# A change to a kernel

A Trainium2 kernel in Tile. Each change is traced through the code before it is run; then its result is given, and at the end why.

## The inputs

From the reference program:

~~~python
D_MODEL = 1024
BATCH = 1
SEQ = 512
DEPTH = 1
HEAD_DIM = 64
N_HEADS_DSA = 8
N_HEADS_MOBA = 8
N_IDX_HEADS = 4
IDX_DIM = 64
DSA_TOPK = 256
MOBA_BLOCK = 256
MOBA_TOPK = 3
N_BUCKETS = 32
MAX_DISTANCE = 128
D_FF = 2816
Q_BLOCK = 128
MOBA_Q_CHUNK = 32
EPS = 1e-6
W_DSA = N_HEADS_DSA * HEAD_DIM
W_MOBA = N_HEADS_MOBA * HEAD_DIM
W_IDX_Q = N_IDX_HEADS * IDX_DIM
SPLIT_SIZES = (W_DSA, W_DSA, W_DSA, W_MOBA, W_MOBA, W_MOBA, W_IDX_Q, IDX_DIM, N_IDX_HEADS, 2 * D_MODEL)
SPLIT_POINTS = tuple(int(v) for v in np.cumsum(SPLIT_SIZES)[:-1])
D_IN = int(sum(SPLIT_SIZES))
kernel_name = 'hybrid_dsa_moba_gated_macaron'
_drawn_inputs = setup_inputs
def setup_inputs(seed: int = 0) -> dict:
    key = jax.random.key(seed)
    ks = jax.random.split(key, 20)
    f32 = jnp.float32
    L = DEPTH
    def dense(k, shape):
        return jax.random.normal(k, shape, f32) * (shape[-2] ** -0.5)
    def gain(k, shape):
        return 1.0 + 0.02 * jax.random.normal(k, shape, f32)
    return {
        'x': jax.random.normal(ks[0], (BATCH, SEQ, D_MODEL), f32),
        'ffn1_norm': gain(ks[1], (L, D_MODEL)),
        'ffn1_w_gu': dense(ks[2], (L, D_MODEL, 2 * D_FF)),
        'ffn1_w_down': dense(ks[3], (L, D_FF, D_MODEL)),
        'mix_norm': gain(ks[4], (L, D_MODEL)),
        'w_in': dense(ks[5], (L, D_MODEL, D_IN)),
        'b_gate': 0.1 * jax.random.normal(ks[6], (L, 2 * D_MODEL), f32),
        'q_norm_dsa': gain(ks[7], (L, HEAD_DIM)),
        'k_norm_dsa': gain(ks[8], (L, HEAD_DIM)),
        'q_norm_moba': gain(ks[9], (L, HEAD_DIM)),
        'k_norm_moba': gain(ks[10], (L, HEAD_DIM)),
        'w_branch_dsa': dense(ks[11], (L, W_DSA, D_MODEL)),
        'w_branch_moba': dense(ks[12], (L, W_MOBA, D_MODEL)),
        'w_out': dense(ks[13], (L, D_MODEL, D_MODEL)),
        'ffn2_norm': gain(ks[14], (L, D_MODEL)),
        'ffn2_w_gu': dense(ks[15], (L, D_MODEL, 2 * D_FF)),
        'ffn2_w_down': dense(ks[16], (L, D_FF, D_MODEL)),
        'rel_bias': 0.1 * jax.random.normal(ks[17], (N_BUCKETS, N_HEADS_DSA + N_HEADS_MOBA), f32),
    }
def setup_inputs(seed=0):
    import zlib
    import numpy as np
    out = dict(_drawn_inputs(seed))
    spreads = {}
    factors = {'ffn1_norm': 4.873,
     'mix_norm': 5.413,
     'b_gate': 8.0,
     'q_norm_dsa': 8.0,
     'k_norm_dsa': 8.0,
     'q_norm_moba': 8.0,
     'k_norm_moba': 8.0,
     'ffn2_norm': 7.302,
     'rel_bias': 5.91}
    for name, (base, spread) in spreads.items():
        noise = np.random.default_rng([zlib.crc32(name.encode()), seed]).standard_normal(out[name].shape)
        drawn = base * np.exp(spread * noise) if base else spread * noise
        out[name] = __import__('jax').numpy.asarray(drawn.astype(out[name].dtype))
    for name, factor in factors.items():
        out[name] = (out[name] * factor).astype(out[name].dtype)
    return out
~~~

## The kernel

This version passes the check below.

~~~python
import math
from contextlib import ExitStack
import numpy as np
import concourse.bass as bass
import concourse.tile as tile
from concourse import mybir
from concourse._compat import with_exitstack
from concourse.masks import make_identity
F32 = mybir.dt.float32
F32R = mybir.dt.float32r
AF = mybir.ActivationFunctionType
ALU = mybir.AluOpType
P = 128
S = 512
D = 1024
F = 2816
DH = 64
NB = 32
TOPK = 128
EPS = 1e-6
BIG = 1e30
NQ = S // P
KD = D // P
NF = F // P
TMPS, RAWS = 9, 2
AHEAD_A, AHEAD_B, GATES, GATES_B = 14, 14, 7, 3
PIN = (0, 20, 28, 31)
LAG = 11
SPIN = 10
HURRY = 200
EVERY = 2
C_QA, C_KA, C_VA, C_QB, C_KB, C_VB, C_QI, C_KI, C_G = 0, 512, 1024, 1536, 2048, 2560, 3072, 3328, 3396
U_QA, U_KA, U_QB, U_KB, U_QI, U_KI, U_G = 0, 4, 8, 12, 16, 18, 19
NOSYNC = mybir.DependencyInfo(mybir.DependencyClass.NoSync, mybir.DependencyReason.DATA)
def f32(ap):
    return ap.bitcast(F32)
@with_exitstack
def block_kernel(ctx, tc, x, gains, wgu1, wd1, w_in, w_v, wb_a, wb_b, w_out, wgu2, wd2, rel_bias, onehot, out):
    nc = tc.nc
    def pool(name, bufs=1, **kw):
        return ctx.enter_context(tc.tile_pool(name=name, bufs=bufs, **kw))
    cp = pool("const")
    sb = pool("sb")
    ps = pool("ps", space=bass.MemoryType.PSUM)
    dr = pool("dr", space=bass.MemoryType.DRAM)
    uid = [0]
    group = {"kind": None, "ops": [], "load": None}
    def table_op(kind, *a, **k):
        def after(prior, make):
            op = make()
            for x in prior:
                tc.add_manual_dep(op.ins, x.ins.name, NOSYNC, reason="table set")
            return op
        if group["kind"] != kind:
            prior, group["kind"], group["ops"], group["load"] = group["ops"][-16:], kind, [], None
            group["load"] = after(prior, lambda: nc.scalar.preload_act_table_set(kind))
        op = after([group["load"]], lambda: nc.scalar.activation(*a, **k))
        group["ops"].append(op)
        return op
    def sigmoid(*a, **k):
        table_op("sigmoid_and_others", *a, AF.Sigmoid, **k)
    def log_exp(out, src, fn, **k):
        table_op("natural_log_exp_and_others", out, src, fn, **k)
    ctx.enter_context(tc.manual_schedule(engines={mybir.EngineType.PE}))
    def T(tag, bufs, shape=(P, S), dt=F32, p=sb):
        uid[0] += 1
        return p.tile(list(shape), dt, tag=tag, name=f"{tag}{uid[0]}", bufs=bufs)
    def tmp(dt=F32):
        return T("tmp", TMPS, (P, S), dt)
    def mmps():
        return T("mm", 3, p=ps)
    def sps():
        return T("s", 2, p=ps)
    def tps():
        return T("pt", 2, p=ps)
    def wtiles(n):
        return (T(t, b, (P, 1024), dt)[:, 0:n] for t, b, dt in (("raw", RAWS, F32), ("whi", 3, F32R), ("wlo", 3, F32R)))
    def wsplit(raw, hi, lo, eng=nc.gpsimd):
        nc.scalar.activation(hi, raw, AF.Copy)
        eng.tensor_sub(lo, raw, f32(hi))
    def wunit(src):
        raw, hi, lo = wtiles(src.shape[1])
        nc.sync.dma_start(raw, src)
        wsplit(raw, hi, lo)
        return tuple(a.rearrange("p (k c) -> p k c", c=P) for a in (hi, lo))
    def mm3(pt, wh, wl, xh, xl, start, stop):
        nc.tensor.matmul(pt, wh, xh, start=start, stop=False)
        nc.tensor.matmul(pt, wh, xl, start=False, stop=False)
        nc.tensor.matmul(pt, wl, xh, start=False, stop=stop)
    def run(gen):
        for _ in gen:
            pass
    def together(gens):
        for _ in zip(*gens):
            pass
        for g in gens:
            run(g)
    def mmk(pt, w, xs):
        wh, wl = w
        n = wh.shape[1]
        for k in range(n):
            mm3(pt, wh[:, k, :], wl[:, k, :], xs[k][0], xs[k][1], k == 0, k == n - 1)
            yield
    def pair_a():
        return T("a", 16, (P, S), F32R), T("a", 16, (P, S), F32R)
    def split(dst, src):
        hi, lo = dst
        nc.scalar.activation(hi, src, AF.Copy)
        nc.vector.tensor_sub(lo, src, f32(hi))
        return dst
    HALF = (slice(0, DH), slice(DH, P))
    ident = cp.tile([P, P], F32, name="ident")
    make_identity(nc, ident)
    onesd = cp.tile([P, P], F32, name="onesd")
    nc.gpsimd.memset(onesd, 1.0 / D)
    bd = cp.tile([P, P], F32R, name="bd")
    nc.gpsimd.memset(f32(bd), 0.0)
    nc.gpsimd.memset(f32(bd)[0:DH, 0:DH], 1.0 / DH)
    nc.gpsimd.memset(f32(bd)[DH:P, DH:P], 1.0 / DH)
    idle = tmp()[:, 0:P]
    nc.vector.memset(idle, 0.0)
    warm = T("o", 1, p=ps)
    for _ in range(SPIN):
        nc.tensor.matmul(warm[:, 0:P], idle, idle, start=True, stop=True)
    G_N1, G_MIX, G_N2, G_BG, G_QA, G_KA, G_QB, G_KB = 0, 8, 16, 24, 40, 41, 42, 43
    gT = cp.tile([P, 44], F32, name="gT")
    nc.scalar.dma_start(gT, gains)
    epst = cp.tile([P, 1], F32, name="epst")
    nc.gpsimd.memset(epst, EPS)
    gqk = cp.tile([P, 4], F32, name="gqk")
    for i, f in enumerate((0.0625, -0.5, 0.0625, -0.5)):
        nc.gpsimd.tensor_scalar(gqk[:, i:i + 1], gT[:, G_QA + i:G_QA + i + 1], f, None, op0=ALU.mult)
    def blocks(a):
        return a.rearrange("p (t c) -> p t c", c=P)
    def rev(a):
        o = a[:, P - 1:P]
        return bass.AP(o.tensor, o.offset, [list(o.ap[0]), [P, NQ], [-1, P]])
    def gcol(i):
        return gT[:, i:i + 1]
    h = [cp.tile([P, S], F32, name=f"h{c}") for c in range(KD)]
    def scaled(c, g0, src):
        xh = T("x", 16, (P, S), F32R)
        xl = T("x", 16, (P, S), F32R)
        g = gcol(g0 + c)
        nc.scalar.activation(xh, src, AF.Copy, scale=g)
        nc.vector.scalar_tensor_tensor(xl, src, g, f32(xh), op0=ALU.mult, op1=ALU.subtract)
        return xh, xl
    def squares(c, ssum):
        if c == 0:
            nc.scalar.activation(ssum, h[c], AF.Square)
        else:
            sq = tmp()
            nc.scalar.activation(sq, h[c], AF.Square)
            nc.vector.tensor_add(ssum, ssum, sq)
    def norm_tile(c, g0, ssum):
        x2 = scaled(c, g0, h[c])
        squares(c, ssum)
        return x2
    def rsqrt_parts(v):
        y, b = tmp(), tmp()
        log_exp(y, v, AF.Ln, bias=epst)
        log_exp(y, y, AF.Exp, scale=-0.5)
        nc.scalar.activation(b, y, AF.Square)
        nc.vector.scalar_tensor_tensor(b, v, EPS, b, op0=ALU.add, op1=ALU.mult)
        return y, b
    def norm_r(ssum):
        p = tps()
        nc.tensor.matmul(p, onesd, ssum, start=True, stop=True)
        y, b = rsqrt_parts(p)
        r = T("R", 1)
        nc.vector.tensor_scalar(y, y, -0.5, None, op0=ALU.mult)
        nc.vector.scalar_tensor_tensor(r, b, -3.0, y, op0=ALU.add, op1=ALU.mult)
        return r
    PARTS = ((0, 8), (8, 8), (16, 6))
    whole, halves = (slice(0, S),), (slice(0, S // 2), slice(S // 2, S))
    def ffn(xs, wgu, wd, after, lead, halves=whole):
        tiles = []
        begun = [0]
        def start():
            f = begun[0]
            if f < NF:
                begun[0] += 1
                for pt, u in ((mmps(), f), (sps(), NF + f)):
                    tiles.append((pt, mmk(pt, wunit(wgu[u]), xs)))
        r = lead(tiles, start, begun)
        for f0, nf in PARTS:
            acts = []
            for f in range(f0, f0 + nf):
                if begun[0] <= f:
                    start()
                if f in hooks:
                    hooks.pop(f)()
                (pg, gg), (pu, gu) = tiles.pop(0), tiles.pop(0)
                run(gg)
                run(gu)
                g1, s, u1 = tmp(), tmp(), tmp()
                nc.vector.tensor_mul(g1, pg, r)
                sigmoid(s, g1)
                nc.vector.tensor_mul(u1, pu, r)
                nc.vector.tensor_mul(g1, g1, s)
                nc.vector.tensor_mul(u1, g1, u1)
                acts.append(split(pair_a(), u1))
            last = f0 + nf == NF
            for c in range(KD):
                w = wunit(wd[c][:, f0 * P:(f0 + nf) * P])
                for b in halves if last and c == KD - 1 else whole:
                    pd = mmps()[:, b]
                    run(mmk(pd, w, [[a[:, b] for a in x] for x in acts]))
                    nc.vector.scalar_tensor_tensor(h[c][:, b], pd, 0.5, h[c][:, b], op0=ALU.mult, op1=ALU.add)
                    if last:
                        after(c, b)
    xs1 = []
    ss1 = T("os", 1)
    def lead1(tiles, start, begun):
        ws = []
        for k in range(KD):
            nc.sync.dma_start(h[k], x[k * P:(k + 1) * P, :])
            if k % 2 == 0:
                pieces = [a.rearrange("p (k u c) -> p k u c", k=2, c=P) for a in wtiles(1024)]
            raw, hi, lo = (a[:, k % 2] for a in pieces)
            for i in range(2):
                nc.sync.dma_start(raw[:, 2 * i:2 * i + 2],
                                  wgu1[i * NF:i * NF + 2, :, k * P:(k + 1) * P].rearrange("u p c -> p u c"))
            ws.append((raw, hi, lo))
        pts = [f() for f in (mmps, mmps, sps, sps)]
        for k, (raw, hi, lo) in enumerate(ws):
            wsplit(raw, hi, lo, nc.vector)
            xs1.append(scaled(k, G_N1, h[k]))
            squares(k, ss1)
            if k == KD - 1:
                r = norm_r(ss1)
            for u, pt in enumerate(pts):
                mm3(pt, hi[:, u], lo[:, u], *xs1[k], k == 0, k == KD - 1)
        for u in (0, 2, 1, 3):
            tiles.append((pts[u], ()))
        begun[0] = 2
        start()
        return r
    tab = cp.tile([NB + 1, 16], F32, name="tab")
    nc.gpsimd.memset(tab, BIG)
    fd = dr.tile([16, 640], F32, name="fd")
    ohs = []
    def load_tables():
        nc.sync.dma_start(tab[0:NB, :], rel_bias)
        for i in range(2):
            ohs.append(tmp()[0:NB + 1, 0:320])
            nc.sync.dma_start(ohs[i], onehot[:, i * 320:(i + 1) * 320])
        nc.scalar.activation(tab[0:NB, :], tab[0:NB, :], AF.Copy, scale=-1.0)
    def make_tables():
        for i in range(2):
            p = tps()
            nc.tensor.matmul(p[0:16, 0:320], tab, ohs[i], start=True, stop=True)
            frev = tmp()[0:16, 0:320]
            nc.vector.tensor_copy(frev, p[0:16, 0:320])
            nc.sync.dma_start(fd[:, i * 320:(i + 1) * 320], frev)
    hooks = {4: load_tables, 6: make_tables}
    def bias_tile(hd):
        t = T("bias", 2)
        f0 = fd[hd:hd + 1, 0:S]
        nc.sync.dma_start(t, bass.AP(f0.tensor, f0.offset, [[1, P], [1, S]]))
        return t
    us = []
    ss2 = T("os", 1)
    ffn(xs1, wgu1, wd1, lambda c, b: us.append(norm_tile(c, G_MIX, ss2)), lead1)
    steps = [0]
    late = []
    def later(n, fn):
        late.append((steps[0] + n, fn))
    def tick():
        steps[0] += 1
        for x in [x for x in late if x[0] <= steps[0]]:
            late.remove(x)
            x[1]()
    def flush():
        while late:
            late.pop(0)[1]()
    def unit(src, xs, post):
        p = mmps()
        for _ in mmk(p, wunit(src), xs):
            tick()
            yield
        post(p)
    def proj(u, post):
        return unit(w_in[u], us, post)
    def ki_post(p):
        kx = tmp()
        nc.vector.tensor_mul(kx, p, r2)
        for b in HALF:
            nc.scalar.activation(ki[0][b, :], kx[0:DH, :], AF.Copy)
        for b in HALF:
            nc.vector.tensor_sub(ki[1][b, :], kx[0:DH, :], f32(ki[0])[0:DH, :])
        wx = tmp()
        nc.scalar.activation(blocks(wx)[DH:DH + 4], rev(kx)[DH:DH + 4], AF.Copy, scale=0.5)
        def tok():
            p = tps()
            for t in range(NQ):
                nc.tensor.transpose(p[:, t * 4:(t + 1) * 4], wx[DH:DH + 4, t * P:(t + 1) * P],
                                    ident[DH:DH + 4, DH:DH + 4])
            nc.vector.tensor_copy(wtok.rearrange("p t c -> p (t c)"), p[:, 0:16])
        later(9, tok)
    def qi_post(p):
        qx = tmp()
        nc.vector.tensor_mul(blocks(qx), rev(p), rev(r2))
        for e, b in enumerate(HALF):
            q = T("a", 16, (P, S), F32R)
            nc.scalar.activation(q[b, :], qx[b, :], AF.Copy)
            nc.vector.tensor_sub(q[HALF[1 - e], :], qx[b, :], f32(q)[b, :])
            qi.append(q)
    def qk_post(p, gain, isq, dst):
        q1 = tmp()
        nc.vector.tensor_mul(q1, p, r2)
        sq = tmp()
        sh, sl = tmp(F32R), tmp(F32R)
        nc.scalar.activation(sh, q1, AF.Square)
        nc.gpsimd.tensor_mul(sq, q1, q1)
        nc.gpsimd.tensor_sub(sl, sq, f32(sh))
        def norm():
            p2 = mmps()
            nc.tensor.matmul(p2, bd, sh, start=True, stop=False)
            nc.tensor.matmul(p2, bd, sl, start=False, stop=True)
            y, b = rsqrt_parts(p2)
            nc.vector.scalar_tensor_tensor(b, b, -3.0, y, op0=ALU.add, op1=ALU.mult)
            t = T("q" if isq else "k", 2, (P, 2, S), F32R)
            if isq:
                nc.vector.tensor_mul(blocks(y), rev(q1), rev(b))
                low = t
            else:
                nc.vector.tensor_mul(y, q1, b)
                low = T("kl", 2, (P, S), F32R)
            for e, h1 in enumerate(HALF):
                h2 = HALF[1 - e]
                g = gain[h1]
                nc.scalar.activation(t[h1, e, :], y[h1, :], AF.Copy, scale=g)
                if not isq:
                    nc.scalar.activation(t[h2, e, :], y[h1, :], AF.Copy, scale=g)
                nc.vector.scalar_tensor_tensor(t[h2, e, :] if isq else low[h1, :], y[h1, :], g, f32(t)[h1, e, :],
                                               op0=ALU.mult, op1=ALU.subtract)
            dst.extend([t] if isq else [t, low])
        later(LAG, norm)
    def v_units(br, j, dsts, bank=mmps):
        vs = []
        def post(t, p):
            for e, v in enumerate(vs):
                src = p[:, e * P:(e + 1) * P].rearrange("p (e d) -> p e d", e=2)
                nc.scalar.activation(v[:, t, :, 0, :], src, AF.Copy, scale=r2T[:, t:t + 1])
                nc.vector.scalar_tensor_tensor(v[:, t, :, 1, :], src, r2T[:, t:t + 1], f32(v)[:, t, :, 0, :],
                                               op0=ALU.mult, op1=ALU.subtract)
        ws = [wunit(w_v[4 * br + 2 * j + i]) for i in range(2)]
        wh, wl = ([a.rearrange("p k c -> p (k c)").rearrange("p (k c) -> p k c", k=4)[:, k] for a in w for k in range(4)]
                  for w in zip(*ws))
        for t in range(NQ):
            if t % 2 == 0:
                p = bank()
            o = p[:, (t % 2) * 256:(t % 2 + 1) * 256]
            b = slice(t * P, (t + 1) * P)
            for k in range(KD):
                mm3(o, us[k][0][:, b], us[k][1][:, b], wh[k], wl[k], k == 0, k == KD - 1)
                if k % 2:
                    tick()
                    yield
            if t == 1:
                vs.extend(T("v", 3, (P, NQ, 2, 2, DH), F32R) for _ in dsts)
                for v, dst in zip(vs, dsts):
                    dst.append(v.rearrange("p t e s d -> p t e (s d)"))
            if t % 2:
                post(t - 1, p[:, 0:256])
                post(t, o)
    def qk_units(br, pr, q, k):
        u = (U_QA, U_QB)[br] + pr
        g = 2 * br
        return [proj(u, lambda p: qk_post(p, gqk[:, g:g + 1], True, q)),
                proj(u + 4, lambda p: qk_post(p, gqk[:, g + 1:g + 2], False, k))]
    ki = [T("a", 16, (P, S), F32R) for _ in range(2)]
    qi = []
    wtok = cp.tile([P, NQ, 4], F32, name="wtok")
    WOFF = (0, 0, 256, 640)
    work = cp.tile([P, 1152], F32, name="work")
    def score(qt, hd):
        W = P * (qt + 1)
        acc = work[:, WOFF[qt]:WOFF[qt] + W]
        b = HALF[hd % 2]
        q = qi[hd][:, qt * P:(qt + 1) * P]
        p = sps()
        nc.tensor.matmul(p[:, 0:W], q, ki[0][:, 0:W], start=True, stop=False)
        nc.tensor.matmul(p[:, 0:W], q[b], ki[1][b, 0:W], start=False, stop=True)
        rl = tmp()
        with tc.high_priority(HURRY):
            nc.scalar.activation(rl[:, 0:W], p[:, 0:W], AF.Relu, scale=0.125)
        wc = wtok[:, qt, hd:hd + 1]
        if hd == 0:
            nc.vector.tensor_scalar(acc, rl[:, 0:W], wc, None, op0=ALU.mult)
        else:
            nc.vector.scalar_tensor_tensor(acc, rl[:, 0:W], wc, acc, op0=ALU.mult, op1=ALU.add)
        if hd == 3:
            dg = acc[:, qt * P:W]
            nc.gpsimd.affine_select(out=dg, in_=dg, pattern=[[-1, P]], compare_op=ALU.is_ge, fill=-3e38,
                                    base=P - 1, channel_multiplier=-1)
    def topk(qt):
        W = P * (qt + 1)
        acc = work[:, WOFF[qt]:WOFF[qt] + W]
        for i in range(TOPK // 8):
            m8 = T("m8", 4, (P, 8))
            op = nc.vector.max(out=m8, in_=acc)
            if i == 0:
                tc.add_manual_dep(op.ins, sums[PIN[qt]].ins.name, NOSYNC, reason="after the attention's own steps")
            nc.vector.match_replace(out=acc, in_to_replace=m8, in_values=acc, imm_value=-2e38)
        nc.vector.tensor_scalar(acc, acc, -2e38, BIG, op0=ALU.not_equal, op1=ALU.mult)
    PTW = 1664
    pts = [[cp.tile([P, PTW], F32R, name=f"pt{i}{j}") for j in range(2)] for i in range(2)]
    for i in range(2):
        for j in range(2):
            nc.gpsimd.memset(f32(pts[i][j])[:, 1408:1536], 0.0)
    sums = {}
    def attention(br, pairs, outs, extra):
        sel = br == 0
        bias, prob, tms, osum = {}, {}, {}, {}
        def table(hd):
            if hd < 8:
                bias[hd] = bias_tile(br * 8 + hd)
        def rows(qt):
            return T(f"l{qt}", 1, (P, P * (qt + 1)))
        def masks(i):
            if sel and i < 32 and i % 4:
                hd, qt = divmod(i, 4)
                W = P * (qt + 1)
                tms[i] = rows(qt)
                nc.gpsimd.tensor_add(tms[i], bias[hd][:, S - W:S], work[:, WOFF[qt]:WOFF[qt] + W])
        def logits(i):
            if i >= 32:
                return
            hd, qt = divmod(i, 4)
            if qt == 0:
                table(hd + 1)
            e = hd % 2
            b = HALF[e]
            (q,), (k, kl), _ = pairs[hd // 2]
            W = P * (qt + 1)
            N = max(W, 256)
            p = sps()
            qb = q[:, e, qt * P:(qt + 1) * P]
            nc.tensor.matmul(p[:, 0:N], qb, k[:, e, 0:N], start=True, stop=False)
            nc.tensor.matmul(p[:, 0:N], qb[b], kl[b, 0:N], start=False, stop=True)
            masks(i + 1)
            pe = tms.pop(i) if i in tms else rows(qt)
            st = T("st", 8, (P, 4))
            with tc.high_priority(HURRY):
                sums[i] = nc.vector.tensor_tensor_reduce(
                    out=pe, in0=p[:, 0:W], in1=pe if sel and qt else bias[hd][:, S - W:S],
                    scale=1.0, scalar=3e38, op0=ALU.add, op1=ALU.min, accum_out=st[:, 0:1])
                log_exp(pe, pe, AF.Exp, bias=st[:, 0:1], scale=-1.0, accum_out=st[:, 1:2])
                nc.vector.reciprocal(st[:, 2:3], st[:, 1:2])
                nc.vector.tensor_scalar(pe, pe, st[:, 2:3], None, op0=ALU.mult)
            prob[i] = pe
        def turn(i):
            hd, qt = divmod(i, 4)
            pe = prob.pop(i)
            pp = tps()
            for kt in range(qt + 1):
                nc.tensor.transpose(pp[:, kt * P:(kt + 1) * P], pe[:, kt * P:(kt + 1) * P], ident)
            def dst(a):
                o = a[:, qt * P + P - 1:qt * P + P]
                return bass.AP(o.tensor, o.offset, [list(o.ap[0]), [384, qt + 1], [-1, P]])
            src = pp[:, 0:(qt + 1) * P].rearrange("p (k c) -> p k c", c=P)
            pth, ptl = pts[hd % 2]
            nc.scalar.activation(dst(pth), src, AF.Copy)
            nc.vector.tensor_sub(dst(ptl), src, dst(f32(pth)))
        def values(hd):
            e = hd % 2
            v = pairs[hd // 2][2][0]
            pth, ptl = pts[hd % 2]
            po = T("o", 1, p=ps)
            for kt in range(NQ):
                q0 = min(kt, 2) * P
                c = 384 * kt + q0
                nc.tensor.matmul(po[:, q0:S], v[:, kt, e, :], pth[:, c:c + S - q0], start=kt == 0, stop=False)
                nc.tensor.matmul(po[:, q0:S], v[:, kt, e, :], ptl[:, c:c + S - q0], start=False, stop=kt == NQ - 1)
            if e == 0:
                osum[0] = T("os", 1)
            ot = tmp()
            with tc.high_priority(HURRY):
                nc.scalar.activation(ot[0:DH, :], po[DH:P, :], AF.Copy)
                nc.vector.tensor_add(osum[0][e * DH:(e + 1) * DH, :], po[0:DH, :], ot[0:DH, :])
            if e == 1:
                outs.append(split(pair_a(), osum[0]))
        table(0)
        logits(0)
        yield 2
        logits(1)
        yield 1
        for i in range(32):
            logits(i + 2)
            yield 1
            turn(i)
            yield 1
            if i % 4 == 1 and i > 4:
                values(i // 4 - 1)
            if extra and i % EVERY == 0:
                extra.pop(0)()
            yield 1
        yield 3
        values(7)
    def weave(att, filler, ahead):
        for _ in range(ahead):
            next(filler, None)
        for n in att:
            for _ in range(n):
                next(filler, None)
    def chain(units):
        for u in units:
            yield from u
    open_q = {}
    def gate(gi, keep):
        def post(p):
            if gi in (3, 4):
                g1 = T("kl", 2)
            elif gi in (5, 6) and gi < GATES:
                g1 = open_q.setdefault(0, T("q", 2, (P, 2, S)) if gi == 5 else None)[:, gi - 5, :]
            else:
                g1 = tmp()
            nc.vector.tensor_mul(g1, p, r2)
            keep[gi] = g1
        return proj(U_G + gi, post)
    def branch(wb, c, o, post):
        return unit(wb[c], o, post)
    def opened(gi):
        g1 = gates.pop(gi)
        sigmoid(g1, g1, bias=gcol(G_BG + gi))
        return g1
    moba, dsa = ([([], [], []) for _ in range(4)] for _ in range(2))
    def qk(br, pr):
        return qk_units(br, pr, *(dsa, moba)[br][pr][0:2])
    def vv(br, j, **kw):
        return v_units(br, j, [a[2] for a in (dsa, moba)[br][2 * j:2 * j + 2]], **kw)
    ps3 = [mmps() for _ in range(2)]
    together([mmk(p, wunit(w_in[U_QB + 4 * i]), us) for i, p in enumerate(ps3)])
    v0 = vv(1, 0, bank=sps)
    next(v0)
    r2 = norm_r(ss2)
    for _ in range(6):
        next(v0)
    p = tps()
    for t in range(NQ):
        nc.tensor.transpose(p[:, t:t + 1], r2[0:1, t * P:(t + 1) * P], ident[0:1, 0:1])
    r2T = cp.tile([P, NQ], F32, name="r2T")
    nc.vector.tensor_copy(r2T, p[:, 0:NQ])
    qk_post(ps3[0], gqk[:, 2:3], True, moba[0][0])
    qk_post(ps3[1], gqk[:, 3:4], False, moba[0][1])
    run(v0)
    for u, post in ((U_KI, ki_post), (U_QI, qi_post), (U_QI + 1, qi_post)):
        run(proj(u, post))
    ob, oa = [], []
    extra = [lambda qt=qt, hd=hd: score(qt, hd) for qt in range(1, NQ) for hd in range(4)]
    gates = {}
    fill = chain(qk(1, 1) + qk(1, 2) + [vv(1, 1)] + qk(1, 3) + [gate(KD + c, gates) for c in range(GATES_B)]
                 + qk(0, 0) + [vv(0, 0)])
    weave(attention(1, moba, ob, extra), fill, AHEAD_B)
    run(fill)
    for qt in range(1, NQ):
        topk(qt)
    mixb = [T("a", 16) for _ in range(KD)]
    for c in range(KD):
        if c + GATES_B < KD:
            run(gate(KD + c + GATES_B, gates))
        g1 = opened(KD + c)
        run(branch(wb_b, c, ob, lambda p: nc.vector.tensor_mul(mixb[c], p, g1)))
    fill = chain(qk(0, 1) + qk(0, 2) + [vv(0, 1)] + qk(0, 3) + [gate(c, gates) for c in range(GATES)])
    weave(attention(0, dsa, oa, []), fill, AHEAD_A)
    run(fill)
    flush()
    mixed = []
    for c in range(KD):
        if c + GATES < KD:
            run(gate(c + GATES, gates))
        g1 = opened(c)
        ma = tmp()
        run(branch(wb_a, c, oa, lambda p: nc.vector.tensor_mul(ma, p, g1)))
        nc.vector.tensor_add(ma, ma, mixb[c])
        if c < 3:
            m = T("kqk"[c], 2, (P, 2, S), F32R)
            dst = m[:, 0, :], m[:, 1, :]
        else:
            dst = pair_a()
        mixed.append(split(dst, ma))
    ss3 = T("os", 1)
    xs2 = []
    def wout_post(c, p):
        nc.vector.tensor_add(h[c], p, h[c])
        xs2.append(norm_tile(c, G_N2, ss3))
    ps2 = [mmps() for _ in range(2)]
    together([mmk(p, wunit(w_out[c]), mixed) for c, p in enumerate(ps2)])
    for c, p in enumerate(ps2):
        wout_post(c, p)
    for c in range(2, KD):
        run(unit(w_out[c], mixed, lambda p: wout_post(c, p)))
    def lead2(tiles, start, begun):
        start()
        together([t[1] for t in tiles])
        start()
        next(tiles[2][1])
        return norm_r(ss3)
    def emit(c, b):
        nc.sync.dma_start(out[c * P:(c + 1) * P, b], h[c][:, b])
    ffn(xs2, wgu2, wd2, emit, lead2, halves)
def _onehot():
    i = np.arange(640)
    d = 511 - i
    df = np.maximum(d, 1).astype(np.float32)
    large = 16 + (np.log(df / np.float32(16)) / np.float32(math.log(8)) * np.float32(16)).astype(np.int32)
    b = np.where(d < 16, d, np.minimum(large, NB - 1))
    b = np.where(d < 0, NB, b)
    return (np.arange(NB + 1)[:, None] == b[None, :]).astype(np.float32)
def _units(w, cols=None, n=P):
    cols = range(0, w.shape[1], n) if cols is None else cols
    return np.stack([w[:, c:c + n].reshape(-1, P, n).transpose(1, 0, 2).reshape(P, -1) for c in cols])
def kernel(**inputs):
    import concourse.bacc as bacc
    from concourse.bass_utils import run_bass_kernel_spmd
    nc = bacc.Bacc("TRN2", target_bir_lowering=False, num_devices=1)
    arrays, args = {}, []
    def add(name, a):
        a = np.ascontiguousarray(a)
        arrays[f"in_{name}_dram"] = a
        args.append(nc.dram_tensor(f"in_{name}_dram", a.shape, mybir.dt.from_np(a.dtype), kind="ExternalInput").ap())
    w = {n: np.asarray(a)[0] for n, a in inputs.items() if n != "rel_bias"}
    gains = [w[n].reshape(-1, P) for n in ("ffn1_norm", "mix_norm", "ffn2_norm", "b_gate")]
    gains += [np.tile(w[n], 2)[None] for n in ("q_norm_dsa", "k_norm_dsa", "q_norm_moba", "k_norm_moba")]
    add("x", w["x"].T)
    add("gains", np.concatenate(gains).T)
    add("ffn1_w_gu", _units(w["ffn1_w_gu"]))
    add("ffn1_w_down", _units(w["ffn1_w_down"]))
    add("w_in", _units(w["w_in"], [c + P * i for c, n in ((C_QA, 4), (C_KA, 4), (C_QB, 4), (C_KB, 4), (C_QI, 2),
                                                          (C_KI, 1), (C_G, 16)) for i in range(n)]))
    add("w_v", np.concatenate([_units(w["w_in"][r:r + S], [c], 256) for c0 in (C_VA, C_VB) for c in (c0, c0 + 256)
                               for r in (0, S)]))
    for name in ("w_branch_dsa", "w_branch_moba", "w_out", "ffn2_w_gu", "ffn2_w_down"):
        add(name, _units(w[name]))
    add("rel_bias", inputs["rel_bias"])
    add("onehot", _onehot())
    o = nc.dram_tensor("out_0_dram", (D, S), F32, kind="ExternalOutput").ap()
    with tile.TileContext(nc) as tc:
        block_kernel(tc, *args, o)
    r = run_bass_kernel_spmd(nc, [arrays], core_ids=[0])
    return np.ascontiguousarray(r.results[0]["out_0_dram"].T)[None]
~~~

## The check

Each version is built for the chip and then run in the instruction-level simulator with its race detector on. The run must end, and the outputs must be finite and agree with the reference within bounds. A version can fail by a data race, a semaphore race, a deadlock, NaN or inf, wrong values, a read of memory that it has not written, or a refusal by the build. The simulator fills memory that was never written with NaN and refuses most reads of bytes that still belong to an earlier tile. Tile gives a tile its slot at its first write; tiles of one tag take their slots in the order in which the code first writes them, while other ready work may be reordered; a deadlock over slots is found when the kernel is built.

## Change 1, to the kernel above

~~~diff
--- before.py
+++ after.py
@@ -22,8 +22,8 @@
 NQ = S // P
 KD = D // P
 NF = F // P
-TMPS, RAWS = 9, 2
-AHEAD_A, AHEAD_B, GATES, GATES_B = 14, 14, 7, 3
+TMPS, RAWS = 7, 3
+AHEAD_A, AHEAD_B, GATES, GATES_B = 16, 14, 7, 3
 PIN = (0, 20, 28, 31)
 LAG = 11
 SPIN = 10
@@ -111,8 +111,6 @@
     HALF = (slice(0, DH), slice(DH, P))
     ident = cp.tile([P, P], F32, name="ident")
     make_identity(nc, ident)
-    onesd = cp.tile([P, P], F32, name="onesd")
-    nc.gpsimd.memset(onesd, 1.0 / D)
     bd = cp.tile([P, P], F32R, name="bd")
     nc.gpsimd.memset(f32(bd), 0.0)
     nc.gpsimd.memset(f32(bd)[0:DH, 0:DH], 1.0 / DH)
@@ -164,8 +162,9 @@
         nc.vector.scalar_tensor_tensor(b, v, EPS, b, op0=ALU.add, op1=ALU.mult)
         return y, b
     def norm_r(ssum):
-        p = tps()
-        nc.tensor.matmul(p, onesd, ssum, start=True, stop=True)
+        p, ones = tps(), tmp()[:, 0:P]
+        nc.gpsimd.memset(ones, 1.0 / D)
+        nc.tensor.matmul(p, ones, ssum, start=True, stop=True)
         y, b = rsqrt_parts(p)
         r = T("R", 1)
         nc.vector.tensor_scalar(y, y, -0.5, None, op0=ALU.mult)
@@ -285,12 +284,12 @@
     def ki_post(p):
         kx = tmp()
         nc.vector.tensor_mul(kx, p, r2)
+        wx = tmp()
+        nc.scalar.activation(blocks(wx)[DH:DH + 4], rev(kx)[DH:DH + 4], AF.Copy, scale=0.5)
         for b in HALF:
             nc.scalar.activation(ki[0][b, :], kx[0:DH, :], AF.Copy)
         for b in HALF:
             nc.vector.tensor_sub(ki[1][b, :], kx[0:DH, :], f32(ki[0])[0:DH, :])
-        wx = tmp()
-        nc.scalar.activation(blocks(wx)[DH:DH + 4], rev(kx)[DH:DH + 4], AF.Copy, scale=0.5)
         def tok():
             p = tps()
             for t in range(NQ):
~~~

### Trace

1. Diff by hunk.
 - Constants: tag "tmp" goes from 9 to 7 slots of 2 KiB, "raw" from 2 to 3 slots of 4 KiB, and `AHEAD_A` from 14 to 16 filler steps before the DSA attention.
 - `onesd` (512 B in the const pool) is removed.
 - `norm_r` takes a "tmp" tile for the 1/D matrix, written by a GpSimd memset and read by the matmul.
 - `ki_post` writes `wx` ahead of `ki[0]` and `ki[1]`.

2. Space. "tmp" gives back 2 × 2048 = 4096 B, "raw" takes 4096 B, and `onesd` gives back 512 B. The total per partition falls by 512 B.

3. `norm_r`. Who writes `ones` before the matmul? `nc.gpsimd.memset(ones, 1.0 / D)` covers all 128 columns that are read, in SBUF, fp32, which GpSimd may write. The matmul reads the same name, so the dependency is tracked. `y` needs `p`, so `ones` has had its last read before `y` takes a slot. No leftover use of `onesd` remains. This closes.

4. `ki_post`. `wx` reads only `kx`, already written by `tensor_mul(kx, p, r2)`; `ki[1]` still follows `ki[0]`. The values are unchanged.

5. Does any place need more than 7 live "tmp" tiles? In `ffn`, `g1`, `s`, `u1` are three, plus two `ohs` tiles held from f=4 to f=6, with slots turning over between units. The two opening `qk_post` calls hold `q1, sh, sl` of the first (3) and `q1, sh, sq, sl` of the second (4), which is 7 and fits exactly; the norm's matmuls later free `sh` and `sl`.

6. The MoBA filler holds longer-lived tiles. `gate(KD + c, gates) for c in range(GATES_B)` gives gi = 8, 9, 10. None is in (3,4) or (5,6), so `g1 = tmp()`. They are first read by `opened(KD + c)`, after `weave`, `run(fill)` and the topk loop. So 3 of 7 slots stay taken, leaving 4 for `qk(0, 0)`.

7. Filler steps: qk(1,1) 1–16, qk(1,2) 17–32, vv(1,1) 33–48, qk(1,3) 49–64, gates 65–88, q unit of qk(0,0) 89–96, k unit 97–104, vv(0,0) 105–120. A post runs on the resume after a unit's eighth yield: q's post at step 97, k's at 105. With `LAG = 11`, q's norm fires at step 107 and k's at 115.
 Attention reaches step 17 + 3i before trip i, so step 97 falls in i=26 and steps 105–107 in i=29. The score work (i = 0 to 22) is over.

8. Slots through those steps, in first-write order `q1, sh, sq, sl`:
 - q post: gates 3 + q1q, shq, sqq, slq = 7. `tensor_sub(sl, sq, f32(sh))` lets sqq go: 6.
 - k post: q1k makes 7. shk must wait.
 - What frees a slot? q's `nc.tensor.matmul(p2, bd, sh...)` and the one with `sl`, at step 107. On the TensorE order before them lie vv(0,0) matmuls, `turn(29)` and `values(6)`; none reads shk, sqk or slk. So they can run and free shq and slq.
 - shk and sqk take those two. Now held: gates 3, q1q, q1k, shk, sqk = 7. slk is next in line.

9. Can anything free a slot for slk? sqk is last read by the subtraction that writes slk itself. shk is read by that subtraction and by k's norm. q1k is read by k's norm, which also needs slk. q1q is read by `tensor_mul(blocks(y), rev(q1), rev(b))`, but `y` and `b` are "tmp" tiles first written after slk (and after `ot` of `values(6)`), so they stand behind it. The gates are released only by the branch products, whose TensorE matmuls come after k's norm matmuls in manual TensorE order. Every holder waits on slk: a cycle.

10. Does the count agree with 9 slots? There: gates 3, q1q, shq, slq, q1k, shk, sqk = 9; freeing shq and slq lets slk in, sqk goes, and `ot`, `y`, `b` follow. The need at slk is 8, so 9 suffice and 7 do not.

11. Remaining places. `AHEAD_A = 16` only shifts filler in the later DSA weave. A third "raw" slot loosens the weight stream; Tile still orders DMA, split and subtraction by access.

12. Weighing: no space, operand or ordering fault was found in the moved lines. The slot cycle at k's `sl` of qk(0,0) does not depend on timing, because first writes of a tag keep code order and TensorE order is fixed. The forecast is a deadlock over "tmp" slots, found during the build.

Verdict before the run: it deadlocks (chance of passing: 4 in 100).

### Result

The version deadlocked.

~~~text
DeadlockException: Deadlock detected!
Tile whi894_4700 (needed by I-4703, InstActivation from kernel.py::79) is waiting for a slot of tag 'whi' of pool 'sb' (bufs=3); all of that tag's slots are held by whi803_4299, whi806_4305, whi889_4665.
Tile raw906_4773 (needed by I-4776, InstDMACopy from kernel.py::83) is waiting for a slot of tag 'raw' of pool 'sb' (bufs=3); all of that tag's slots are held by raw893_4699, raw897_4719, raw902_4753.
Tile bias992_5193 (needed by I-5194, InstDMACopy from kernel.py::259) is waiting for a slot of tag 'bias' of pool 'sb' (bufs=2); all of that tag's slots are held by bias956_5067, bias957_5069.
Tile tmp801_4294 (needed by I-4297, InstTensorTensor from kernel.py::315) is waiting for a slot of tag 'tmp' of pool 'sb' (bufs=7); all of that tag's slots are held by tmp713_3927, tmp738_4029, tmp758_4122, tmp779_4213, tmp798_4290, tmp799_4292, tmp800_4293.
Tile l1994_5198 (needed by I-5199, InstTensorTensor from kernel.py::426) is waiting for a slot of tag 'l1' of pool 'sb' (bufs=1); all of that tag's slots are held by l1959_5074.
Tile l21004_5243 (needed by I-5244, InstTensorTensor from kernel.py::426) is waiting for a slot of tag 'l2' of pool 'sb' (bufs=1); all of that tag's slots are held by l2971_5107.
Tile l31008_5269 (needed by I-5270, InstTensorTensor from kernel.py::426) is waiting for a slot of tag 'l3' of pool 'sb' (bufs=1); all of that tag's slots are held by l3978_5136.
If the tiles on a line above must be live at the same time, raise bufs= for their tag or give some of them another tag.
  line 639, in kernel: with tile.TileContext(nc) as tc:
~~~

## Trying a fix

Steps 8 and 9 found this: tmp801 is slk, tmp713, tmp738 and tmp758 are the gates, tmp779 is q1q and tmp798 to tmp800 are q1k, sqk and shk. A repair must leave slk a seventh slot; restoring tmp slots beside three raw slots would cost scarce SBUF.

~~~diff
--- before.py
+++ after.py
@@ -24,5 +24,5 @@
 NF = F // P
 TMPS, RAWS = 7, 3
-AHEAD_A, AHEAD_B, GATES, GATES_B = 16, 14, 7, 3
+AHEAD_A, AHEAD_B, GATES, GATES_B = 16, 14, 7, 2
 PIN = (0, 20, 28, 31)
 LAG = 11
~~~

Two gates, q1q, q1k, shk and sqk make six, so slk takes the seventh slot. The last units move eight steps earlier: q's norm at 99 frees two slots, but its b must wait until k's norm matmuls at 107 free shk and slk. Those need an mm slot, which looks free, and values(6) before them has its o slot. The branch loop computes the third gate. Space is unchanged. The remaining risk is another tight tmp or mm count. Chance of passing: 84 in 100.

The patched version passed the check.

The run confirms that `slk` gets a slot with `GATES_B` at 2 and that no stall remains in the build or the simulator; the patched version was not run on a chip. The patch cures the fault. It gives up one gate's overlap with the MoBA attention, since the branch loop now computes that gate. The forecast's wait of `b` until step 107 was not observed separately, and no other printed place shows a need for mending.

## Why change 1 failed

The check's rule decides the case: a tag's slots go out by first write in code order, so a later tile cannot pass the one that waits. TensorE, under `manual_schedule`, keeps its order too, so the gates' readers cannot come forward. Before the change, nine `tmp` slots covered the three parked gates and the five tiles that the next two posts need at `sl`.

On a chip. The build stops while the instructions are being ordered, so no program exists and nothing reaches a chip.

The trace in hindsight. The forecast was right, by the real cause. Steps 6 to 9 decided it and hold, as does step 10's need of 8. The result settles that the opening pair of `qk_post` calls in step 5 was not the stall. The patched version keeps `norm_r`, `ki_post`, `AHEAD_A` at 16, seven `tmp` slots and three `raw` slots, so none of these was a fault by itself in that run.

To carry over. When a tag's `bufs` is cut, count the tiles parked across later units (here the gates and q1q), add the next unit's peak at its last first write, and ask whether any holder can be freed without that write.
